# A change to a kernel

A Trainium2 kernel in Tile. Each change is traced through the code before it is run; then its result is given, and at the end why.

## The inputs

From the reference program:

~~~python
D_MODEL = 1024
BATCH = 1
SEQ = 512
DEPTH = 4
GRID_W = 64
CTX_LEN = 256
N_MIXERS = 3
HEAD_DIM = 64
WA_HEADS = D_MODEL // HEAD_DIM
WA_KV_HEADS = WA_HEADS // 4
WA_GROUP = WA_HEADS // WA_KV_HEADS
WINDOW = 128
BLOCK = 128
DA_HEADS = D_MODEL // (2 * HEAD_DIM)
D_FF = 128 * ((8 * D_MODEL // 3 + 127) // 128)
CONV_W = 3
ROPE_BASE = 10000.0
EPS = 1e-6
F32 = jnp.float32
kernel_name = "hybrid_interleaved_dit_trunk"
_drawn_inputs = setup_inputs
def setup_inputs(seed: int = 0) -> dict:
    key = jax.random.key(seed)
    ks = iter(jax.random.split(key, 256))
    def nrm(shape, scale):
        return jax.random.normal(next(ks), shape, F32) * scale
    def gain(n):
        return 1.0 + nrm((n,), 0.02)
    D = D_MODEL
    p = {}
    p["x"] = nrm((BATCH, SEQ, D), 1.0)
    p["c"] = nrm((BATCH, D), 1.0)
    p["ctx"] = nrm((BATCH, CTX_LEN, D), 1.0)
    p["c_ctx"] = nrm((D,), 1.0)
    for i in range(DEPTH):
        kind = i % N_MIXERS
        pre = "l%d_" % i
        p[pre + "ada_w"] = nrm((D, 6 * D), 0.5 * D ** -0.5)
        p[pre + "ada_b"] = nrm((6 * D,), 0.02)
        p[pre + "norm1"] = gain(D)
        p[pre + "norm2"] = gain(D)
        if kind == 0:
            p[pre + "sc_in"] = nrm((D, 3 * D), D ** -0.5)
            p[pre + "sc_conv"] = nrm((CONV_W, D), CONV_W ** -0.5)
            p[pre + "sc_out"] = nrm((D, D), D ** -0.5)
        elif kind == 1:
            p[pre + "wa_qkv"] = nrm((D, (WA_HEADS + 2 * WA_KV_HEADS) * HEAD_DIM), D ** -0.5)
            p[pre + "wa_qnorm"] = gain(HEAD_DIM)
            p[pre + "wa_knorm"] = gain(HEAD_DIM)
            p[pre + "wa_sink"] = nrm((WA_HEADS,), 0.5)
            p[pre + "wa_out"] = nrm((WA_HEADS * HEAD_DIM, D), (WA_HEADS * HEAD_DIM) ** -0.5)
        else:
            p[pre + "da_qkv"] = nrm((D, 3 * D), D ** -0.5)
            p[pre + "da_qnorm"] = gain(HEAD_DIM)
            p[pre + "da_knorm"] = gain(HEAD_DIM)
            p[pre + "da_lq1"] = nrm((HEAD_DIM,), 0.1)
            p[pre + "da_lk1"] = nrm((HEAD_DIM,), 0.1)
            p[pre + "da_lq2"] = nrm((HEAD_DIM,), 0.1)
            p[pre + "da_lk2"] = nrm((HEAD_DIM,), 0.1)
            p[pre + "da_subln"] = gain(2 * HEAD_DIM)
            p[pre + "da_out"] = nrm((D, D), D ** -0.5)
        p[pre + "ffn_up"] = nrm((D, 2 * D_FF), D ** -0.5)
        p[pre + "ffn_conv_w"] = nrm((CONV_W, D_FF), CONV_W ** -0.5)
        p[pre + "ffn_conv_b"] = nrm((D_FF,), 0.02)
        p[pre + "ffn_down"] = nrm((D_FF, D), D_FF ** -0.5)
    return p
def setup_inputs(seed=0):
    import zlib
    import numpy as np
    out = dict(_drawn_inputs(seed))
    spreads = {}
    factors = {'l0_norm1': 3.896,
     'l0_norm2': 8.0,
     'l0_ffn_conv_b': 8.0,
     'l1_ada_b': 2.936,
     'l1_norm1': 8.0,
     'l1_norm2': 8.0,
     'l1_wa_qnorm': 8.0,
     'l1_wa_knorm': 8.0,
     'l1_wa_sink': 8.0,
     'l1_ffn_conv_b': 24.05,
     'l2_norm1': 30.78,
     'l2_norm2': 22.522,
     'l2_da_qnorm': 39.249,
     'l2_da_knorm': 45.543,
     'l2_da_lq1': 16.773,
     'l2_da_lk1': 3.392,
     'l2_da_lq2': 64.0,
     'l2_da_lk2': 5.394,
     'l2_da_subln': 64.0,
     'l2_ffn_conv_b': 32.589,
     'l3_norm1': 5.43,
     'l3_norm2': 64.0,
     'l3_ffn_conv_b': 64.0}
    for name, (base, spread) in spreads.items():
        noise = np.random.default_rng([zlib.crc32(name.encode()), seed]).standard_normal(out[name].shape)
        drawn = base * np.exp(spread * noise) if base else spread * noise
        out[name] = jnp.asarray(drawn.astype(out[name].dtype))
    for name, factor in factors.items():
        out[name] = (out[name] * factor).astype(out[name].dtype)
    return out
~~~

## The kernel

This version passes the check below. Parts that the changes do not touch are left out, as marked.

~~~python
import math
from contextlib import ExitStack
from itertools import islice
import concourse.bass as bass
import concourse.tile as tile
from concourse import mybir
from concourse.masks import make_identity
F32 = mybir.dt.float32
F32R = mybir.dt.float32r
AF = mybir.ActivationFunctionType
ALU = mybir.AluOpType
AX = mybir.AxisListType
PSUM = bass.MemoryType.PSUM
P = 128
PRM = dict(res1=6, pg0=140, pg1=180, dir=2, wx=0, pin=0, plo=((), ()), nb=2, nl=4, lead=2, nadd='DDD', mid=(0, 0, 0), rope='PP', c1w=7, l1w=8, o1=16, s1=0, r1=6, pf0=17, pf1=33, vd1=7, ord=0, w2=12, o2=24, s2=7, v2=6, r2=8, res=2, kp=0, vp=18, t0=5, t1=4, t2=3, t3=3, ks='A', ksl='D', st='A', stl='P', qT2='A', oraw='A', qs='A', qsl='D', qT1='A', mh='A', ml='P', m='A', kT='A', vh='A', vl='P', comb='P')
KEEP = (2, 3, 4)
EARLY = (4, 5)
PADS = (32, 56)
XPAD = 48
D = 1024
KC = D // P
SEQ = 512
CTX = 256
TOK = SEQ + CTX
D_FF = 2816
NF = D_FF // P
DEPTH = 4
HD = 64
EPS = 1e-6
LAM_INIT = 0.8 - 0.6 * math.exp(-0.3 * 2)
LAT = (0, SEQ, 0)
H0, H1 = (0, SEQ // 2, 0), (0, SEQ // 2, SEQ // 2)
CTXS = (1, CTX, 0)
REGIONS = (CTXS, LAT)
OFF = {0: 0, 1: SEQ}
def parts_of(regions):
    return [q for r in regions for q in ((H0, H1) if r is LAT else (r,))]
GRP = 2
class Trunk:
    def __init__(self, tc, A, out, stop=None):
        self.tc, self.nc, self.A, self.out, self.stop = tc, tc.nc, A, out, stop
        self.xside = "left"
    def plan_weights(self):
        A = self.A
        w = []
        def pairs(n, up, down):
            for kind, c in self.pair_order(n):
                w.extend(up(c) if kind == "up" else [down[c]])
        for l in range(DEPTH):
            if l % 3 == 0:
                win = A[f"l{l}_sc_in"]
                pairs(KC, lambda c: [win[part * KC + c] for part in (1, 2, 0)], A[f"l{l}_sc_out"])
            elif l == 1:
                for grp in (2, 0, 1):
                    for kp in range(KC // 2):
                        w.append(A["l1_wa_qkv"][grp, kp])
                for c in range(KC):
                    w.append(A["l1_wa_out"][c])
            else:
                for grp in (2, 3, 0, 1, 4, 5):
                    for kp in range(KC // 2):
                        w.append(A["l2_da_qkv"][grp, kp])
                for c in range(KC):
                    w.append(A["l2_da_out"][c])
            wup = A[f"l{l}_ffn_up"]
            pairs(NF, lambda f: [wup[NF + f], wup[f]], A[f"l{l}_ffn_down"])
        self.wplan = w
        self.wlimit = len(w)
        self.wpos = 0
        self.wready = []
        self.rest = ()
        self.pin = 0
        self.wraw = []
        self.LA = 4
        self.LR = 7
        self.filler = []
    def _fetch(self, keep=False):
        i = len(self.wraw)
        raw = self.wpool.tile([P, D], F32, name=f"wr{i}", tag="wr", bufs=self.WR)
        dma = self.nc.sync.dma_start(raw, self.wplan[i])
        if keep or i < 4:
            self.tc.keep_in_program_order(dma)
        self.wraw.append(raw)
    def _split(self, keep=False):
        i = len(self.wready)
        raw = self.wraw[i]
        self.wready.append(self._halves(raw, i, keep or i in KEEP or self.pin > 0))
        self.pin -= 1
        self.wraw[i] = None
    def _halves(self, raw, i, keep=False):
        hi = self.wpool.tile([P, D], F32R, name=f"wh{i}", tag="wh", bufs=self.WS)
        lo = self.wpool.tile([P, D], F32R, name=f"wl{i}", tag="wl", bufs=self.WS)
        keep = self.tc.keep_in_program_order if keep else (lambda ins: ins)
        keep(self.nc.scalar.copy(hi, raw))
        keep(self.nc.vector.tensor_tensor(lo, raw, hi.bitcast(F32), ALU.subtract))
        return hi, lo
    def prefetch(self, n):
        for _ in range(n):
            if len(self.wready) < self.wpos + 5:
                self._split(True)
            self.wlimit = max(self.wlimit, len(self.wready))
            yield
    def get_w(self, src):
        i = self.wpos
        while len(self.wraw) < min(len(self.wplan), i + self.LR):
            self._fetch()
        while len(self.wready) < max(i + 1, min(self.wlimit, i + self.LA + 1)):
            self._split()
        assert self.wplan[i] is src or repr(self.wplan[i]) == repr(src)
        self.wpos += 1
        r = self.wready[i]
        self.wready[i] = None
        return r
    def ps(self, name):
        return self.pp.tile([P, 1024], F32, name=name, tag="ps", bufs=2)
    def pb(self, name):
        return self.pp.tile([P, 512], F32, name=name, tag="pb", bufs=4)
    def pt(self, name):
        return self.pp.tile([P, 512], F32, name=name, tag="pb", bufs=4)
    def small(self, n, name):
        return self.cp.tile([P, n], F32, name=name, tag=f"sm{n}", bufs=8)
    def ntmp(self, name, dt=F32):
        return self.cp.tile([P, SEQ], dt, name=name, tag="nt", bufs=4)
    def cpy(self, k, out, x):
        e = PRM[k]
        if e == "A":
            self.nc.scalar.copy(out, x)
        else:
            (self.nc.vector if e == "D" else self.nc.gpsimd).tensor_copy(out, x)
    def tt(self, k, out, a, b, op):
        (self.nc.vector if PRM[k] == "D" else self.nc.gpsimd).tensor_tensor(out, a, b, op)
    def mm3(self, ps, wh, wl, xh, xl, first, last):
        mm = self.nc.tensor.matmul
        mm(ps, wh, xh, start=first, stop=False)
        mm(ps, wh, xl, start=False, stop=False)
        mm(ps, wl, xh, start=False, stop=last)
    def tr(self, out, x):
        self.nc.tensor.transpose(out.bitcast(F32R), x, self.identr)
    def rstd(self, v, src, n, width):
        nc = self.nc
        nc.vector.tensor_scalar(v, src, 1.0 / width, EPS, ALU.mult, ALU.add)
        r = self.small(n, "rstd")
        nc.gpsimd.tensor_tensor(r, v, self.mhalf[:, :n], ALU.pow)
        return r
    def bcast_cols(self, ps, r, n):
        for t in range(n):
            self.nc.tensor.matmul(ps[:, t * P:(t + 1) * P], r[:, t:t + 1].to_broadcast([P, P]), self.ident,
                                  start=True, stop=True)
    def setup(self, es):
        tc, nc, A = self.tc, self.nc, self.A
        self.cp = cp = es.enter_context(tc.tile_pool(name="const", bufs=1))
        self.pp = es.enter_context(tc.tile_pool(name="psum", bufs=1, space=PSUM))
        self.WR, self.WS = 3, 5
        self.wpool = es.enter_context(tc.tile_pool(name="w", bufs=1))
        es.enter_context(tc.tile_pool(name="top", bufs=1, side="right")).tile([P, 56], F32, name="top")
        npk = self.A["pack"].shape[1]
        cp.tile([P, PADS[0]], F32, name="pad0")
        pk = cp.tile([P, -(-npk // 64) * 64 + 16], F32, name="pack")
        nc.sync.dma_start(pk[:, :npk], self.A["pack"])
        pos = 0
        def take(*dims):
            nonlocal pos
            n = math.prod(dims)
            v = pk[:, pos:pos + n]
            pos += n
            if len(dims) == 2:
                return v.rearrange("p (a b) -> p a b", b=dims[1])
            return v
        craw = take(KC, 2)
        self.cpair = cp.tile([P, KC, 2], F32, name="csilu")
        nc.scalar.activation(self.cpair, craw, AF.Silu)
        eye = self.ntmp("eye")[:, :P]
        make_identity(nc, eye)
        self.identr = cp.tile([P, P], F32R, name="identr")
        nc.vector.tensor_copy(self.identr, eye)
        self.ident = self.identr.bitcast(F32)
        self.ones = cp.tile([P, 2], F32, name="ones")
        nc.gpsimd.memset(self.ones, 1.0)
        self.mhalf = cp.tile([P, 16], F32, name="mhalf")
        nc.gpsimd.memset(self.mhalf, -0.5)
        self.ada_b = [take(6, KC) for _ in range(DEPTH)]
        self.g1 = [take(KC) for _ in range(DEPTH)]
        self.g2 = [take(KC) for _ in range(DEPTH)]
        self.fcw = [take(NF, 3) for _ in range(DEPTH)]
        self.fcb = [take(NF) for _ in range(DEPTH)]
        self.scw = {l: take(KC, 3) for l in (0, 3)}
        self.sink = take(16)
        self.subln = take(1)
        self.mods = {}
        for l in range(DEPTH):
            for s in ((0, 1) if l < 3 else (0,)):
                self.mods[l, s] = cp.tile([P, 6, KC], F32, name=f"mod{l}_{s}")
        hL = [cp.tile([P, SEQ], F32, name=f"hL{k}") for k in range(KC)]
        cp.tile([P, PADS[1]], F32, name="pad1")
        self.hC2 = [cp.tile([P, 2, CTX], F32, name=f"hC{k}") for k in range(KC // 2)]
        hC = [self.hC2[k // 2][:, k % 2, :] for k in range(KC)]
        self.h = {0: hL, 1: hC}
    def load_h(self):
        for k in range(KC):
            self.tc.keep_in_program_order(self.nc.sync.dma_start(self.h[1][k], self.A["ctx"][k]))
        for k in range(KC):
            self.tc.keep_in_program_order(self.nc.sync.dma_start(self.h[0][k], self.A["x"][k]))
    def ada_vecs(self, l, m):
        return (0, 1) if l < 2 or (l == 2 and m < 2) else (0,)
    def ada_first(self):
        nc = self.nc
        for j in range(KC):
            if j in EARLY:
                self._fetch(True)
                self._split()
            acc = self.pb(f"adaf{j}")
            for i in range(2):
                raw = self.first.tile([P, KC // 2, 2 * P], F32, name=f"adaf{j}_{i}", tag="raw", bufs=5)
                self.tc.keep_in_program_order(nc.sync.dma_start(raw, self.A["l0_ada_first"][j, i]))
                for k in range(KC // 2):
                    nc.tensor.matmul(acc[:, :2 * P], self.cwide[:, i * KC // 2 + k], raw[:, k],
                                     start=i + k == 0, stop=i * k == KC // 2 - 1)
            row = self.ntmp("adarow")[:, :2 * P]
            nc.scalar.copy(row, acc[:, :2 * P])
            for m in range(2):
                nc.tensor.transpose(acc[:, (2 + m) * P:(3 + m) * P], row[:, m * P:(m + 1) * P], self.ident)
            cols = acc[:, 2 * P:].rearrange("p (m v e) -> p m v e", m=2, v=2)[:, :, :, 0]
            md = self.first.tile([P, 2, 2], F32, name=f"md{j}", tag="md", bufs=KC)
            nc.vector.tensor_tensor(md, cols, self.ada_b[0][:, 0:2, j:j + 1].to_broadcast([P, 2, 2]), ALU.add)
            gs = self.first.tile([P, 2], F32, name=f"gs{j}", tag="gs", bufs=KC)
            nc.vector.scalar_tensor_tensor(gs, md[:, 1, :], 1.0, self.g1[0][:, j:j + 1].to_broadcast([P, 2]),
                                           ALU.add, ALU.mult)
            self.mods1.append((md[:, 0, :], gs))
            yield
    def ada_mod(self, l, m):
        nc = self.nc
        vecs = self.ada_vecs(l, m)
        acc = {v: self.adap.tile([P, D], F32, name=f"acc{l}_{m}_{v}", tag=f"acc{v}", bufs=2 - v) for v in vecs}
        raws = []
        def load(k):
            raw = self.adap.tile([P, D], F32, name=f"adaw{l}_{m}_{k}", tag="ar", bufs=2)
            keep(nc.sync.dma_start(raw, self.A[f"l{l}_ada_w"][k, m]))
            raws.append(raw)
        keep = self.tc.keep_in_program_order
        load(0)
        for k in range(KC):
            if k + 1 < KC:
                load(k + 1)
            yield
            raw = raws.pop(0)
            for v in vecs:
                c = self.cpair[:, k, v:v + 1]
                if k == 0:
                    keep(nc.scalar.activation(acc[v], raw, AF.Copy, scale=c))
                else:
                    keep(nc.vector.scalar_tensor_tensor(acc[v], raw, c, acc[v], ALU.mult, ALU.add))
        for v in reversed(vecs):
            nc.gpsimd.partition_all_reduce(acc[v], acc[v], P, bass.bass_isa.ReduceOp.add)
            i = (l * 6 + m) * 2 + v
            nc.gpsimd.dma_start(self.arow[i:i + 1, :], acc[v][0:1, :])
            col = self.small(KC, "acol")
            nc.gpsimd.dma_start(col, self.arow[i].rearrange("(k p) -> p k", p=P))
# ... lines 258 to 260 left out
    def ada_run(self, which):
        for l, m in which:
            yield from self.ada_mod(l, m)
    def tick(self, n):
        for _ in range(n):
            if next(self.ada, "end") == "end":
                break
    def norm_steps(self, l, s, second, first):
        nc = self.nc
        sid, T, off = s
# ... lines 271 to 276 left out
        def gain():
            nc.vector.scalar_tensor_tensor(gsc, mod[:, base + 1, :], 1.0, g, ALU.add, ALU.mult)
        if not first:
            gain()
        acc = self.ntmp("nacc")[:, :T]
        direct = 0 if first else PRM["dir"]
        sums = [acc]
        for k in range(KC):
            if k == 0:
                nc.scalar.activation(acc, h[0], AF.Square)
            elif k >= KC - direct:
                sq = self.ntmp("nsl")[:, :T]
                nc.scalar.activation(sq, h[k], AF.Square)
                sums.append(sq)
            else:
                sq = self.ntmp("nsq")[:, :T]
                nc.scalar.activation(sq, h[k], AF.Square)
                (nc.vector if first and PRM["nadd"][2 * off // SEQ if sid == 0 else 2] == "D" else nc.gpsimd).tensor_tensor(acc, acc, sq, ALU.add)
            yield
        yield
# ... lines 297 to 299 left out
        for t in range(nt):
            for i, x in enumerate(sums):
                nc.tensor.matmul(pst[:, t * P:t * P + 2], x[:, t * P:(t + 1) * P], self.ones[:, :2],
                                 start=i == 0, stop=i == len(sums) - 1)
        v = self.small(nt, "nv")
# ... lines 305 to 310 left out
        if whole not in self.xn_next:
            self.xn_next[whole] = [[xp.tile([P, whole[1]], F32R, name=f"x{x}{sid}_{k}", tag=f"x{x}{sid}", bufs=KC)
# ... lines 313 to 316 left out
        for k in range(KC):
            if first:
                t = self.first.tile([P, T], F32, name=f"nt{sid}_{off}_{k}", tag="nt", bufs=3 * KC)
# ... lines 320 to 322 left out
        for k, (hi, lo) in enumerate(xs):
            if first:
                sh, gk = [x[:, sid:sid + 1] for x in self.mods1[k]]
                t1 = ts[k]
                nc.scalar.activation(hi, t1, AF.Identity, bias=sh, scale=gk)
                nc.gpsimd.tensor_scalar(t1, t1, gk, 1.0, ALU.mult, ALU.mult)
            else:
                sh, gk = mod[:, base, k:k + 1], gsc[:, k:k + 1]
                t1 = self.cp.tile([P, T], F32, name="nt1", tag="n1", bufs=3)
                nc.vector.scalar_tensor_tensor(t1, h[k], gk, rb, ALU.mult, ALU.mult)
                nc.scalar.activation(hi, t1, AF.Identity, bias=sh)
            if not first and k in PRM["plo"][sid]:
                nc.scalar.activation(t1, t1, AF.Identity, bias=sh)
                nc.gpsimd.tensor_tensor(lo, t1, hi.bitcast(F32), ALU.subtract)
            else:
                nc.vector.scalar_tensor_tensor(lo, t1, sh, hi.bitcast(F32), ALU.add, ALU.subtract)
            if k % 2 or first:
                yield
    def project(self, src, xn, parts, name, acc=None, split=False):
        if acc is None:
            if split:
                out = {sid: self.pb(name) for sid, _, _ in parts}
            else:
                ps = self.ps(name)
                out = {0: ps[:, :SEQ], 1: ps[:, SEQ:TOK], "all": ps}
            acc = self.get_w(src), out
        (wh, wl), out = acc
        for s in parts:
            sid, T, off = s
            o = out[sid][:, off:off + T]
            for k in range(KC):
                xh, xl = xn[s][k]
                w = slice(k * P, (k + 1) * P)
                self.mm3(o, wh[:, w], wl[:, w], xh, xl, k == 0, k == KC - 1)
        return acc
    def phase_start(self, srcs, xn, regions):
        n = PRM["nb"] if len(regions) == 2 else PRM["nl"]
        self.pre = [self.project(src, xn, parts_of(regions)[:-1], f"pre{i}", split=i >= 2) for i, src in enumerate(srcs[:n])]
    def projected(self, src, xn, regions, name):
        parts = parts_of(regions)
        if self.pre:
            return self.project(src, xn, parts[-1:], name, self.pre.pop(0))[1]
        return self.project(src, xn, regions, name)[1]
# ... lines 366 to 380 left out
    def begin(self, s, first=False):
        if self.next is None or s not in parts_of(self.next[1]):
            return iter(())
        if self.xn_next is None:
            self.close_x()
            self.open_x()
            self.xn_next = {}
        return self.norm_steps(self.next[0], s, self.next[2], first)
    def boundary(self, seq, gate, before=()):
# ... lines 390 to 427 left out
    def fill(self, n):
        while n and self.filler:
            if next(self.filler[0], self) is self:
                self.filler.pop(0)
            else:
                n -= 1
    def pads(self, y, streams):
        self.gp = []
        y.tile([P, 48], F32, name="ypad")
        for i in range(2):
            g = y.tile([P, TOK + 16], F32, name=f"gp{i}")
            for col in (0, SEQ + 1, TOK + 2):
                self.nc.gpsimd.memset(g[:, col:col + 1], 0.0)
            self.gp.append(g)
    def taps(self, y, gp, w, b, n):
        nc = self.nc
        t = y.tile([P, TOK + 16], F32, name="cv", tag="cv", bufs=3)[:, :n]
        if b is None:
            nc.vector.tensor_scalar(t, gp[:, 1:1 + n], w[:, 1:2], 1.0, ALU.mult, ALU.mult)
        else:
            nc.vector.tensor_scalar(t, gp[:, 1:1 + n], w[:, 1:2], b, ALU.mult, ALU.add)
        nc.vector.scalar_tensor_tensor(t, gp[:, 0:n], w[:, 0:1], t, ALU.mult, ALU.add)
        nc.vector.scalar_tensor_tensor(t, gp[:, 2:2 + n], w[:, 2:3], t, ALU.mult, ALU.add)
        return t
    def unit(self, y, t, ps, streams):
        nc = self.nc
        W = sum(T for _, T, _ in streams)
        m = y.tile([P, TOK], F32, name="fm", tag="fm", bufs=2)
        for sid, T, _ in streams:
# ... lines 457 to 459 left out
        hi = y.tile([P, TOK], F32R, name="mh", tag="mh", bufs=2 * GRP)
        lo = y.tile([P, TOK], F32R, name="ml", tag="ml", bufs=2 * GRP)
        nc.scalar.copy(hi[:, :W], m[:, :W])
        nc.vector.tensor_tensor(lo[:, :W], m[:, :W], hi[:, :W].bitcast(F32), ALU.subtract)
        return {sid: (hi[:, OFF[sid]:OFF[sid] + T], lo[:, OFF[sid]:OFF[sid] + T]) for sid, T, _ in streams}
    def span(self, streams):
        return TOK + 1 if len(streams) == 2 else SEQ
    @staticmethod
    def pair_order(n):
        order = []
        for g in range(0, n - 2, GRP):
            order += [("up", c) for c in range(g, g + GRP)]
            if g:
                order += [("down", c) for c in range(g - GRP, g)]
        return order + [("up", n - 2), ("up", n - 1)] + [("down", c) for c in range(n - 4, n)]
    def pairs(self, n, up, rows, gate, streams, ticks):
        us = {}
        ws = []
        for kind, c in self.pair_order(n):
            if kind == "up":
# ... lines 480 to 482 left out
                continue
            if c == n - 4 and PRM["wx"]:
                self.wlimit = min(len(self.wplan), self.wpos + 4 + PRM["wx"])
            ws.append(self.get_w(rows[c]))
            if c < n - 4 and len(ws) == GRP:
# ... lines 488 to 494 left out
        self.wlimit = len(self.wplan)
        self.pin = PRM["pin"]
    def ffn(self, l, xn, streams, y, ticks=0):
        nc, A = self.nc, self.A
# ... lines 499 to 514 left out
    def conv_mixer(self, l, xn, streams, y, ticks=0):
        nc, A = self.nc, self.A
        n = self.span(streams)
        W = sum(T for _, T, _ in streams)
        win = A[f"l{l}_sc_in"]
        def up(c):
# ... lines 521 to 524 left out
            cs = y.tile([P, TOK], F32, name="cs", tag="fm", bufs=2)
# ... lines 526 to 535 left out
    def rope_table(self, l, which, yt):
        nc, A = self.nc, self.A
        if which == "q":
            g = self.cp.tile([P, 2, HD], F32, name=f"gain{l}q", tag="n1", bufs=3)
        else:
            g = yt.tile([P, 2, HD], F32, name=f"gain{l}k")
# ... lines 542 to 546 left out
        for i, name in enumerate(("cos", "sin")):
            if which == "q":
                t = self.cp.tile(n4, F32, name=f"{name}{l}q", tag="n1", bufs=3)
            else:
                t = yt.tile(n4, F32, name=f"{name}{l}k")
# ... lines 552 to 555 left out
    def qk_post(self, ps, n, tab, tt, out, y):
# ... lines 557 to 563 left out
        t0 = self.ntmp("pt0")[:, :n * HD]
# ... lines 565 to 571 left out
        u = y.tile([P, 512], F32, name="pu", tag="pt", bufs=self.PT)[:, :n * HD]
        nc.vector.tensor_tensor(u.rearrange("p (h d) -> p h d", d=HD), t0.rearrange("p (h d) -> p h d", d=HD),
                                gc[:, tt, None, :].to_broadcast(sh3), ALU.mult)
        w = y.tile([P, 512], F32, name="pw", tag="pt", bufs=self.PT)[:, :n * HD]
# ... lines 576 to 581 left out
        (nc.vector if PRM['rope'][self.rl] == 'D' else nc.gpsimd).tensor_tensor(out, u, w, ALU.add)
    def tok_x(self, xn, tt):
        s, o = ((H0, H1, CTXS)[tt // 2], tt % 2 * P)
        return [(xh[:, o:o + P], xl[:, o:o + P]) for xh, xl in xn[s]]
# ... lines 586 to 599 left out
    def window_gqa(self, xn):
        nc, A = self.nc, self.A
        yc = self.tc.tile_pool(name="y1", bufs=1, side=self.yside)
        y = yc.__enter__()
        NT = TOK // P
# ... lines 605 to 610 left out
        kT1 = {0: y.tile([P, 4, SEQ], F32R, name="kT1L"), 1: y.tile([P, 4, CTX], F32R, name="kT1C")}
        kT2 = {0: y.tile([P, 4, SEQ], F32R, name="kT2L"), 1: y.tile([P, 4, CTX], F32R, name="kT2C")}
        vs = [y.tile([P, 4, 2, HD], F32R, name=f"v{t}") for t in range(NT)]
        ytc = self.tc.tile_pool(name="yt1", bufs=1, side=self.yside)
# ... lines 615 to 617 left out
        def rope_tt(tt):
            return tt if tt < SEQ // P else None
        def post_kv(tt, ps):
# ... lines 621 to 623 left out
            kr = yt.tile([P, 512], F32, name="kr", tag="pt", bufs=self.PT)[:, :256]
            self.qk_post(ps[:, 0:256], 4, tabs["k"], rope_tt(tt), kr, yt)
            ks = yt.tile([P, 4, 2, HD], F32R, name="ks", tag="pt", bufs=self.PT)
            kl = yt.tile([P, 4, 2, HD], F32R, name="kl", tag="pt", bufs=self.PT)
# ... lines 628 to 642 left out
        yqc = self.tc.tile_pool(name="yq1", bufs=1, side=self.yside)
        yq = yqc.__enter__()
        qraw = [yq.tile([P, D], F32, name=f"qraw{t}") for t in range(NT)]
        ytc = self.tc.tile_pool(name="yt1q", bufs=1, side=self.yside)
        ytq = ytc.__enter__()
        for grp in range(2):
            def post_q(tt, ps, grp=grp):
                self.qk_post(ps, 8, tabs["q"], rope_tt(tt), qraw[tt][:, grp * 512:(grp + 1) * 512], ytq)
# ... lines 651 to 653 left out
        mc = self.tc.tile_pool(name="mid", bufs=1, side=self.xside)
        mp = mc.__enter__()
        xb = self.open_x()
        maskf = xb.tile([P, 2, P], F32, name="maskf", tag="P", bufs=10)
# ... lines 658 to 661 left out
        mask = xb.tile([P, 2, P], F32R, name="mask")
        nc.vector.tensor_copy(mask, maskf)
        sel = xb.tile([P, P], F32R, name="sel")
        sinkx = xb.tile([P, 64], F32R, name="sinkx")
# ... lines 666 to 675 left out
        xb.tile([P, XPAD], F32, name="xpad")
        def pre(j, tt):
            half = j % 2
            qs = self.ntmp("qs", F32R).rearrange("p (h e d) -> p h e d", e=2, d=HD)
            q3 = qraw[tt][:, j * 256:(j + 1) * 256].rearrange("p (h d) -> p h d", d=HD)
            self.cpy("qs", qs[:, :, half, :], q3)
            self.tt("qsl", qs[:, :, 1 - half, :], q3, qs[:, :, half, :].bitcast(F32), ALU.subtract)
            pt = self.pb("pqt")
            for i in range(4):
                self.tr(pt[:, i * P:(i + 1) * P], qs[:, i].rearrange("p a d -> p (a d)"))
            qT = self.ntmp("qT", F32R).rearrange("p (i t) -> p i t", i=4)
            self.cpy("qT1", qT, pt.rearrange("p (i t) -> p i t", i=4))
            return qT
        def keys_of(tt):
            if tt >= SEQ // P:
                return [4, 5], 0, 0
            b0, b1 = max(0, tt - 1), min(SEQ // P - 1, tt + 1)
            return list(range(b0, b1 + 1)) + [4, 5], b0, (b1 - b0 + 1) * P
        def scores(u):
# ... lines 695 to 703 left out
            for i in range(4):
# ... lines 705 to 720 left out
                p = xb.tile([P, 641], F32, name="pP", tag="P", bufs=10)[:, :nk + 1]
# ... lines 722 to 731 left out
        def values(u):
            pr, s, tt, j, first, last = units[u]
            plist = pls.pop(u)
            if first:
                mids[s] = [mp.tile([P, 4, 256], F32R, name=f"m{x}", tag=f"m{x}", bufs=2) for x in "hl"]
# ... lines 737 to 741 left out
            for n in range(len(keys) + 1):
                if n < len(keys):
# ... lines 744 to 746 left out
                    th = xb.tile([P, 512], F32R, name="aTh", tag="aT", bufs=4)
                    tl = xb.tile([P, 512], F32R, name="aTl", tag="aT", bufs=4)
# ... lines 749 to 752 left out
                if n:
                    vw = vs[keys[n - 1]][:, j].rearrange("p a d -> p (a d)")
                    for i, t in enumerate(ts.pop(0)):
                        nc.tensor.matmul(po, vw, t, start=n == 1 and i == 0, stop=n == len(keys) and i == 1)
                    yield
            o = tt % 2 * P
            m = self.ntmp("m").rearrange("p (c t) -> p c t", c=4)
            pv = po.rearrange("p (c t) -> p c t", c=4)
            self.cpy("m", m[hs], pv[HD:])
            nc.vector.tensor_tensor(m[hs], pv[:HD], m[hs], ALU.add)
            self.cpy("mh", mh[hs, :, o:o + P], m[hs])
            self.tt("ml", ml[hs, :, o:o + P], m[hs], mh[hs, :, o:o + P].bitcast(F32), ALU.subtract)
            if last:
                if pr not in ws:
                    ws[pr] = [self.get_w(A["l1_wa_out"][pr * 4 + c]) for c in range(4)]
                us = [{s: (mh[:, c, :], ml[:, c, :])} for c in range(4)]
                if pr and s is H0 and PRM["res1"]:
                    self.rest = self.down_steps(us, ws[pr], gate, [[s]], (self.pb,))
                    self.filler.append(islice(self.rest, KC - PRM["res1"]))
                elif pr == 0 or s is not H1:
                    self.filler.append(self.down_steps(us, ws[pr], gate, [[s]], (self.pb,)))
# ... lines 774 to 778 left out
        ORD = ["0C1", "C01"]
        ORD = [[{"C": C, "0": L0, "1": L1}[x] for x in o] for o in ORD]
# ... lines 781 to 787 left out
        for u, (pr, s, tt, j, first, last) in enumerate(units):
            w = PRM['c1w'] if s is CTXS else PRM['l1w']
            nk = len(keys_of(tt)[0])
            tasks.append((at, at + w, PRM['s1'], scores(u)))
            tasks.append((at + PRM['o1'], at + w + PRM['o1'] + PRM['vd1'], 2 * nk + 1, values(u)))
            at += w
        if PRM['pf1']:
            tasks.append((PRM['pf0'], PRM['pf1'], 4, self.prefetch(4)))
            tasks.append((PRM['pg0'], PRM['pg1'], 4, self.prefetch(4)))
        self.timeline(tasks, PRM['r1'] / 24)
        self.wlimit = len(self.wplan)
        self.fill(1000)
# ... lines 800 to 813 left out
    def diff_attn(self, xn):
        nc, A = self.nc, self.A
        yc = self.tc.tile_pool(name="y2", bufs=1, side=self.yside)
        y = yc.__enter__()
        NT = TOK // P
        self.PT, self.rl = 3, 1
        ytc = self.tc.tile_pool(name="yt2", bufs=1, side=self.yside)
        dr = self.tc.tile_pool(name="vsp", bufs=1, space=bass.MemoryType.DRAM)
        vsp = dr.__enter__().tile([2, 8, P, NT, P], F32R, name="vspill")
        nlam = y.tile([P, 64], F32, name="nlam")[:, :1]
        kT = [y.tile([P, 8, TOK], F32R, name=f"kT{grp}") for grp in range(2)]
        qraw = {}
        for t in range(4):
            qraw[0, t] = self.hC2[t].rearrange("p a t -> p (a t)")
            qraw[1, t] = y.tile([P, 512], F32, name=f"qraw1_{t}")
        yt = ytc.__enter__()
        tabs = {which: self.rope_table(2, which, yt) for which in "kq"}
        lq = yt.tile([P, 4, HD], F32, name="lq", tag="pt", bufs=self.PT)
        nc.sync.dma_start(lq, A["l2_lam"])
        lp = yt.tile([P, 2, HD], F32, name="lp", tag="pt", bufs=self.PT)
        nc.vector.tensor_tensor(lp, lq[:, 0:2, :], lq[:, 2:4, :], ALU.mult)
# ... lines 835 to 841 left out
        for grp in range(2):
            def post_k(tt, ps, grp=grp):
                kr = yt.tile([P, 512], F32, name="kr", tag="pt", bufs=self.PT)
                self.qk_post(ps, 8, tabs["k"], tt if tt < 4 else None, kr, yt)
                pt = self.ps("pkt")
                for g in range(2):
                    ks = yt.tile([P, 2, 4, HD], F32R, name="ks", tag="pt", bufs=self.PT)
                    k4 = kr[:, g * 256:g * 256 + 256].rearrange("p (h c d) -> p h c d", c=2, d=HD)
                    nc.scalar.copy(ks[:, :, 0::3, :], k4)
                    self.tt('ksl', ks[:, :, 1:3, :], k4, ks[:, :, 0::3, :].bitcast(F32), ALU.subtract)
                    for i in range(4):
                        self.tr(pt[:, (4 * g + i) * P:(4 * g + i + 1) * P],
                                ks[:, i // 2, 2 * (i % 2):2 * (i % 2) + 2].rearrange("p e d -> p (e d)"))
                nc.scalar.copy(kT[grp][:, :, tt * P:(tt + 1) * P], pt.rearrange("p (i t) -> p i t", t=P))
            self.tok_project([A["l2_da_qkv"][2 + grp, kp] for kp in range(4)], xn, tts, post_k)
        for grp in range(2):
            def post_q(tt, ps, grp=grp):
                self.qk_post(ps, 8, tabs["q"], tt, qraw[grp, tt], yt)
            self.tok_project([A["l2_da_qkv"][grp, kp] for kp in range(4)], xn, tts[:4], post_q)
        states = [dict() for _ in range(8)]
        def vprep(hd):
            states[hd]["v"] = []
            for i in range(2):
                v = xv.tile([P, NT, P], F32R, name="vhl"[::1 + i], tag="vhl", bufs=4)
                nc.gpsimd.dma_start(v, vsp[i, hd])
                states[hd]["v"].append(v)
            yield
        def qprep(hd, tt):
            st = xb.tile([P, 4, 2, HD], F32R, name="qst", tag="qst", bufs=2)
            qc = (hd % 4) * P
            q3 = qraw[hd // 4, tt][:, qc:qc + P].rearrange("p (c d) -> p c d", c=2)
            q4 = q3[:, :, None, :].to_broadcast([P, 2, 2, HD])
            self.cpy("st", st[:, 0:2], q4)
            self.tt("stl", st[:, 2:4], q4, st[:, 0:2].bitcast(F32), ALU.subtract)
            pt = self.pb("pqt")
            for c in range(4):
                self.tr(pt[:, c * P:(c + 1) * P], st[:, c].rearrange("p a d -> p (a d)"))
            qT = xb.tile([P, 4, P], F32R, name="qT", tag="qT", bufs=2)
            self.cpy("qT2", qT, pt.rearrange("p (c t) -> p c t", c=4))
            return qT
        def scores(v):
            hd, qp = divmod(v, 2)
            st = states[hd]
            if qp == 0:
                st["s0"] = self.small(4, "s0")
                st["oraw"] = self.ntmp("oraw")
            av = avs[v] = []
            s0 = st["s0"]
            qTs = {0: qprep(hd, 2 * qp)}
            yield
            for n in range(2):
                tt = 2 * qp + n
                qT = qTs.pop(n)
                s1 = self.small(1, "s1")
                sums = [s0[:, tt:tt + 1], s1]
                pts = []
                for c in range(2):
                    s = self.ps("psS")
                    for a, b in ((0, 512), (512, 768)):
                        kt = kT[hd // 4][:, 2 * (hd % 4) + c, a:b]
                        nc.tensor.matmul(s[:, a:b], qT[:, c, :], kt, start=True, stop=False)
                        nc.tensor.matmul(s[:, a:b], qT[:, 2 + c, :], kt, start=False, stop=True)
                    nm = self.small(1, "nm")
                    nc.vector.tensor_reduce(nm, s[:, :TOK], axis=AX.X, op=ALU.max, negate=True)
                    p = xb.tile([P, TOK], F32, name="pP", tag="P", bufs=6)
# ... lines 907 to 912 left out
                rs = self.small(1, "rs")
                nc.vector.reciprocal(rs, s1)
                nc.vector.scalar_tensor_tensor(rs, rs, nlam, s0[:, tt:tt + 1], ALU.mult, ALU.mult)
                nc.gpsimd.tensor_scalar(pts[1], pts[1], rs, 1.0, ALU.mult, ALU.mult)
                self.tt("comb", pts[0], pts[0], pts[1], ALU.add)
                av.append(pts[0])
        def values(v):
            hd, qp = divmod(v, 2)
            st, av = states[hd], avs.pop(v)
            (vh, vl), oraw = st["v"], st["oraw"]
            po = self.pb("pO")[:, :256]
            ts = []
            for n in range(0, NT + 2, 2):
                if n < NT:
                    pT = self.pt("pPT")
                    for b in range(2):
                        for i in range(2):
                            nc.tensor.transpose(pT[:, b * 256 + i * P:b * 256 + (i + 1) * P],
                                                av[i][:, (n + b) * P:(n + b + 1) * P], self.ident)
                    th = xb.tile([P, 2, 256], F32R, name="aTh", tag="aT", bufs=4)
                    tl = xb.tile([P, 2, 256], F32R, name="aTl", tag="aT", bufs=4)
                    pv = pT.rearrange("p (b t) -> p b t", b=2)
                    nc.scalar.copy(th, pv)
                    nc.vector.tensor_tensor(tl, pv, th.bitcast(F32), ALU.subtract)
                    ts.append((th, tl))
                    yield
                if n:
                    th, tl = ts.pop(0)
                    for b in range(2):
                        t = n - 2 + b
                        self.mm3(po, vh[:, t, :], vl[:, t, :], th[:, b, :], tl[:, b, :], t == 0, t == NT - 1)
                    yield
            self.cpy("oraw", oraw[:, qp * 256:(qp + 1) * 256], po)
            if v == 15:
                self.last_finish = finish(st)
            elif qp == 1:
                self.filler.append(finish(st))
                if hd % 2:
                    g = out_proj(hd)
                    self.filler.append(islice(g, 8 - PRM['res']) if hd == 5 else g)
                    if hd == 5:
                        self.rest = g
        def finish(st):
            oraw, s0 = st["oraw"], st["s0"]
            sq = self.ntmp("osq")
            nc.scalar.activation(sq, oraw, AF.Square)
            yield
            pss = self.pb("oss")
            for t in range(4):
                nc.tensor.matmul(pss[:, t * P:t * P + 2], sq[:, t * P:(t + 1) * P], self.ones, start=True, stop=True)
            e = self.small(4, "oe")
            nc.vector.scalar_tensor_tensor(e, s0, EPS, s0, ALU.mult, ALU.mult)
# ... lines 965 to 971 left out
            self.bcast_cols(pst, r, 4)
            on = self.ntmp("on")
            nc.vector.scalar_tensor_tensor(on, oraw, subg, pst, ALU.mult, ALU.mult)
            mh = mp.tile([P, SEQ], F32R, name="mh", tag="mh", bufs=3)
            ml = mp.tile([P, SEQ], F32R, name="ml", tag="ml", bufs=3)
            nc.scalar.copy(mh, on)
            nc.vector.tensor_tensor(ml, on, mh.bitcast(F32), ALU.subtract)
            us.append({0: (mh, ml)})
            yield
        gate = {0: self.mods[2, 0][:, 2, :]}
        avs, us = {}, []
        def out_proj(hd):
            ws = [self.get_w(A["l2_da_out"][hd - 1 + i]) for i in range(2)]
            yield from self.down_steps([us.pop(0), us.pop(0)], ws, gate, [[LAT]], (self.pb,))
        for grp in range(2):
            def post_v(tt, ps, grp=grp):
                p3 = ps.rearrange("p (h e) -> p h e", h=4)
                hl = [yt.tile([P, 4, P], F32R, name=f"v{x}", tag="pt", bufs=self.PT) for x in "hl"]
                nc.scalar.copy(hl[0], p3)
                nc.vector.tensor_tensor(hl[1], p3, hl[0].bitcast(F32), ALU.subtract)
                for x, v in zip((vsp[0], vsp[1]), hl):
                    nc.sync.dma_start(x[grp * 4:grp * 4 + 4, :, tt, :].rearrange("h p e -> p h e").bitcast(F32), v.bitcast(F32))
            self.tok_project([A["l2_da_qkv"][4 + grp, kp] for kp in range(4)], xn, tts, post_v)
        ytc.__exit__(None, None, None)
        self.close_x()
        mc = self.tc.tile_pool(name="mid", bufs=1, side=self.xside)
        mp = mc.__enter__()
        xb = self.open_x()
        vc = self.tc.tile_pool(name="v2", bufs=1, side=self.xside)
        xv = vc.__enter__()
        tasks = []
        off, W = PRM['o2'], PRM['w2']
        for v in range(16):
            tasks.append((W * v, W * v + W, PRM['s2'], scores(v)))
            tasks.append((W * v + off, W * v + W + off, PRM['v2'], values(v)))
        for hd in range(8):
            tasks.append((2 * W * hd + off - PRM['vp'], 2 * W * hd + off, 1, vprep(hd)))
        self.timeline(tasks, PRM['r2'] / 24)
        self.fill(1000)
        for _ in self.last_finish:
            next(self.rest, None)
        for _ in self.rest:
            pass
        self.last = us, [self.get_w(A["l2_da_out"][6 + i]) for i in range(2)]
        dr.__exit__(None, None, None)
        vc.__exit__(None, None, None)
        self.close_x()
        yc.__exit__(None, None, None)
        self.xside = self.yside
        self.boundary([(s, *self.last, True) for s in (H0, H1)], gate)
        mc.__exit__(None, None, None)
    def run(self):
        tc, nc = self.tc, self.nc
        es = ExitStack()
        self.setup(es)
        dp = es.enter_context(tc.tile_pool(name="arow", bufs=1, space=bass.MemoryType.DRAM))
        self.arow = dp.tile([12 * DEPTH, D], F32, name="adarows")
        self.plan_weights()
        adac = tc.tile_pool(name="ada", bufs=1, side=self.yside)
        self.adap = adac.__enter__()
        cw = self.adap.tile([P, KC, 2, P // 2], F32, name="cwide", tag="ar", bufs=2)
        nc.vector.tensor_copy(cw, self.cpair[:, :, :, None].to_broadcast([P, KC, 2, P // 2]))
        self.cwide = cw.rearrange("p k v e -> p k (v e)")
        stc = tc.tile_pool(name="first", bufs=1, side=self.yside)
        self.first = stc.__enter__()
        self.mods1 = []
        ada = self.ada_first()
        for _ in range(PRM['lead']):
            next(ada)
        self.load_h()
        self.xc = None
        self.xside = "left"
        self.xn_next = None
        self.next = (0, REGIONS, False)
        norms = [self.begin(s, True) for s in parts_of(REGIONS)]
        for i, nrm in enumerate(norms):
            for _ in range(PRM['mid'][i]):
                next(ada)
            while next(nrm) != "stats":
                pass
        for j in range(KC):
            if len(self.mods1) <= j:
                next(ada)
            for nrm in norms:
                next(nrm)
        for _ in ada:
            pass
        stc.__exit__(None, None, None)
        self.ada = self.ada_run([(0, m) for m in (2, 4, 3)])
        phases = [(0, REGIONS, False), (0, REGIONS, True), (1, REGIONS, False), (1, REGIONS, True),
                  (2, REGIONS, False), (2, (LAT,), True), (3, (LAT,), False), (3, (LAT,), True)]
        for i, (l, streams, second) in enumerate(phases):
            xn, self.xn_next = self.xn_next, None
            self.next = phases[i + 1] if i + 1 < len(phases) else None
            if l % 3 == 0 and not second:
                yc = tc.tile_pool(name=f"y{i}", bufs=1, side=self.yside)
                y = yc.__enter__()
                self.pads(y, streams)
                self.conv_mixer(l, xn, streams, y, ticks=PRM['t0'])
            elif not second:
                (self.window_gqa if l == 1 else self.diff_attn)(xn)
            else:
                if l % 3:
                    yc = tc.tile_pool(name=f"y{i}", bufs=1, side=self.yside)
# ... lines 1076 to 1079 left out
                if l in (1, 2):
                    adac = tc.tile_pool(name=f"ada{l}", bufs=1, side=self.yside)
                    self.adap = adac.__enter__()
                    self.ada = self.ada_run([(l + 1, m) for m in (1, 0, 2, 4, 3, 5)])
                self.ffn(l, xn, streams, y, ticks=PRM[f't{l + 1}'] if l < 3 else 3)
# ... lines 1085 to 1099 left out
        for k in range(KC):
            nc.sync.dma_start(self.out[k], self.h[0][k])
        if self.stop:
            for k in range(KC):
                nc.sync.dma_start(self.A["dbg"][k], self.h[1][k])
        es.close()
    def open_x(self):
        self.xc = self.tc.tile_pool(name="x", bufs=1, side=self.xside)
        self.xp = self.xc.__enter__()
        return self.xp
    def close_x(self):
        if self.xc is not None:
            self.xc.__exit__(None, None, None)
            self.xc = None
    @property
    def yside(self):
        return "right" if self.xside == "left" else "left"
    def done(self, name):
        return self.stop == name
def _layout(i):
# ... lines 1120 to 1122 left out
    C = np.ascontiguousarray
    def chan(v):
        return C(v.reshape(-1, P).T)
    a["x"] = C(f["x"][0].T.reshape(KC, P, SEQ))
    a["l0_ada_first"] = C(f["l0_ada_w"].reshape(2, KC // 2, P, 6, KC, P)[:, :, :, :2].transpose(4, 0, 2, 1, 3, 5).reshape(KC, 2, P, KC // 2, 2 * P))
    a["ctx"] = C(f["ctx"][0].T.reshape(KC, P, CTX))
    for l in range(DEPTH):
        p = f"l{l}_"
        a[p + "ada_w"] = C(f[p + "ada_w"].reshape(KC, P, 6, D).transpose(0, 2, 1, 3))
        def cols(w):
            return C(w.reshape(KC, P, -1, P).transpose(2, 1, 0, 3).reshape(-1, P, D))
        def rows(w):
            return C(w.reshape(-1, P, D))
        def groups(w):
            return C(w.reshape(KC // 2, 2, P, -1, 512).transpose(3, 0, 2, 1, 4).reshape(-1, KC // 2, P, D))
        a[p + "ffn_up"] = cols(f[p + "ffn_up"])
        a[p + "ffn_down"] = rows(f[p + "ffn_down"])
        if l % 3 == 0:
            a[p + "sc_in"] = cols(f[p + "sc_in"])
            a[p + "sc_out"] = rows(f[p + "sc_out"])
            continue
# ... lines 1144 to 1149 left out
    def taps(w):
        return w.reshape(3, -1, P).transpose(2, 1, 0)
    def rep(v):
        return np.broadcast_to(v, (P,) + v.shape)
    def gain(g):
        return rep(np.stack([g, g.reshape(2, 2, HD // 4)[:, ::-1].reshape(HD)]))
    L = range(DEPTH)
# ... lines 1157 to 1176 left out
def kernel(**inputs):
# ... lines 1178 to 1182 left out
    A = {k: nc.dram_tensor(k, v.shape, mybir.dt.from_np(v.dtype), kind="ExternalInput").ap() for k, v in arrays.items()}
    out = nc.dram_tensor("out", (KC, P, SEQ), F32, kind="ExternalOutput").ap()
# ... lines 1185 to 1190 left out
~~~

## The check

Each version is built for the chip and then run in the instruction-level simulator with its race detector on. The run must end, and the outputs must be finite and agree with the reference within bounds. A version can fail by a data race, a semaphore race, a deadlock, NaN or inf, wrong values, a read of memory that it has not written, or a refusal by the build. The simulator fills memory that was never written with NaN and refuses most reads of bytes that still belong to an earlier tile. Tile gives a tile its slot at its first write; tiles of one tag take their slots in the order in which the code first writes them, while other ready work may be reordered; a deadlock over slots is found when the kernel is built. The race detector takes semaphore waits and drains, with what follows from them, as order. Queue order serves between TensorE's matmuls and transposes, except in the row-tile case below; on another engine it does not order a compute instruction's write after an earlier compute instruction's read, whatever the distance. It also counts as data races, when nothing orders them, two engines on one PSUM bank and 32-partition quadrant, reads included; two matmuls from different row tiles of one tiling mode into one bank and quadrant; and two Pool instructions in which different Q7 cores both read or both write the same 16 partitions, the cores being counted from each operand's start partition. A wait on an engine's compute instruction covers its earlier compute instructions. Most reads of SBUF or PSUM bytes last written under another tensor's name are refused, padding included.

## Change 1, to the kernel above

~~~diff
--- before.py
+++ after.py
@@ -12,9 +12,10 @@
 AX = mybir.AxisListType
 PSUM = bass.MemoryType.PSUM
 P = 128
-PRM = dict(res1=6, pg0=140, pg1=180, dir=2, wx=0, pin=0, plo=((), ()), nb=2, nl=4, lead=2, nadd='DDD', mid=(0, 0, 0), rope='PP', c1w=7, l1w=8, o1=16, s1=0, r1=6, pf0=17, pf1=33, vd1=7, ord=0, w2=12, o2=24, s2=7, v2=6, r2=8, res=2, kp=0, vp=18, t0=5, t1=4, t2=3, t3=3, ks='A', ksl='D', st='A', stl='P', qT2='A', oraw='A', qs='A', qsl='D', qT1='A', mh='A', ml='P', m='A', kT='A', vh='A', vl='P', comb='P')
+PRM = dict(res1=6, pg0=140, pg1=180, dir=2, wx=0, pin=0, plo=((), ()), nb=2, nl=4, lead=4, nadd='DDD', mid=(0, 0, 0), rope='PP', c1w=7, l1w=8, o1=16, s1=0, r1=6, pf0=17, pf1=33, vd1=7, ord=0, w2=12, o2=24, s2=7, v2=6, r2=8, res=2, kp=0, vp=18, t0=5, t1=4, t2=3, t3=3, ks='A', ksl='D', st='A', stl='P', qT2='A', oraw='A', qs='A', qsl='D', qT1='A', mh='A', ml='P', m='A', kT='A', vh='A', vl='P', comb='P')
 KEEP = (2, 3, 4)
 EARLY = (4, 5)
+LOADS = {0: [(1, "ctx", range(8))], 1: [(0, "x", range(2))], 2: [(0, "x", range(2, 5))], 3: [(0, "x", range(5, 8))]}
 PADS = (32, 56)
 XPAD = 48
 D = 1024
@@ -195,11 +196,10 @@
         self.hC2 = [cp.tile([P, 2, CTX], F32, name=f"hC{k}") for k in range(KC // 2)]
         hC = [self.hC2[k // 2][:, k % 2, :] for k in range(KC)]
         self.h = {0: hL, 1: hC}
-    def load_h(self):
-        for k in range(KC):
-            self.tc.keep_in_program_order(self.nc.sync.dma_start(self.h[1][k], self.A["ctx"][k]))
-        for k in range(KC):
-            self.tc.keep_in_program_order(self.nc.sync.dma_start(self.h[0][k], self.A["x"][k]))
+    def load_h(self, j):
+        for sid, name, ks in LOADS.get(j, ()):
+            for k in ks:
+                self.tc.keep_in_program_order(self.nc.sync.dma_start(self.h[sid][k], self.A[name][k]))
     def ada_vecs(self, l, m):
         return (0, 1) if l < 2 or (l == 2 and m < 2) else (0,)
     def ada_first(self):
@@ -209,17 +209,17 @@
                 self._fetch(True)
                 self._split()
             acc = self.pb(f"adaf{j}")
+            raws = []
             for i in range(2):
                 raw = self.first.tile([P, KC // 2, 2 * P], F32, name=f"adaf{j}_{i}", tag="raw", bufs=5)
                 self.tc.keep_in_program_order(nc.sync.dma_start(raw, self.A["l0_ada_first"][j, i]))
-                for k in range(KC // 2):
-                    nc.tensor.matmul(acc[:, :2 * P], self.cwide[:, i * KC // 2 + k], raw[:, k],
-                                     start=i + k == 0, stop=i * k == KC // 2 - 1)
-            row = self.ntmp("adarow")[:, :2 * P]
-            nc.scalar.copy(row, acc[:, :2 * P])
+                raws.append(raw)
+            self.load_h(j)
             for m in range(2):
-                nc.tensor.transpose(acc[:, (2 + m) * P:(3 + m) * P], row[:, m * P:(m + 1) * P], self.ident)
-            cols = acc[:, 2 * P:].rearrange("p (m v e) -> p m v e", m=2, v=2)[:, :, :, 0]
+                for k in range(KC):
+                    nc.tensor.matmul(acc[:, 2 * m:2 * m + 2], raws[k // (KC // 2)][:, k % (KC // 2), m * P:(m + 1) * P],
+                                     self.cpair[:, k, :], start=k == 0, stop=k == KC - 1)
+            cols = acc[:, :4].rearrange("p (m v) -> p m v", m=2)
             md = self.first.tile([P, 2, 2], F32, name=f"md{j}", tag="md", bufs=KC)
             nc.vector.tensor_tensor(md, cols, self.ada_b[0][:, 0:2, j:j + 1].to_broadcast([P, 2, 2]), ALU.add)
             gs = self.first.tile([P, 2], F32, name=f"gs{j}", tag="gs", bufs=KC)
@@ -1029,16 +1029,12 @@
         self.plan_weights()
         adac = tc.tile_pool(name="ada", bufs=1, side=self.yside)
         self.adap = adac.__enter__()
-        cw = self.adap.tile([P, KC, 2, P // 2], F32, name="cwide", tag="ar", bufs=2)
-        nc.vector.tensor_copy(cw, self.cpair[:, :, :, None].to_broadcast([P, KC, 2, P // 2]))
-        self.cwide = cw.rearrange("p k v e -> p k (v e)")
         stc = tc.tile_pool(name="first", bufs=1, side=self.yside)
         self.first = stc.__enter__()
         self.mods1 = []
         ada = self.ada_first()
         for _ in range(PRM['lead']):
             next(ada)
-        self.load_h()
         self.xc = None
         self.xside = "left"
         self.xn_next = None
~~~

### Trace

1. The hunks in order.
   - `PRM['lead']` goes from 2 to 4, and a new dict `LOADS` is added.
   - `load_h` takes `j` and issues only the h loads listed for `j`.
   - In `ada_first`, both `raw` DMAs of a trip are issued before any matmul, and `self.load_h(j)` follows them. The matmul operands swap: `raw` becomes stationary, `self.cpair[:, k, :]` moving, and the output is `acc[:, 2*m:2*m+2]`. The `adarow` copy and the two transposes go, and `cols` becomes `acc[:, :4]`.
   - In `run`, the `cwide` tile (tag `ar`) and its copy go, as does the single `load_h()` call.

2. Coverage of the loads. `LOADS[0]` gives ctx 0..7, `LOADS[1]` x 0,1, `LOADS[2]` x 2,3,4 and `LOADS[3]` x 5,6,7. All sixteen `h[sid][k]` are written once. Could a norm read `h` before its DMA exists in program order? `for _ in range(PRM['lead']): next(ada)` runs j=0..3, since each `next` ends at the `yield` after `mods1.append`. Only then are `norms` created and stepped. With lead still 2, x 2..7 would have come too late; with 4 they do not. Later trips j=4..7 get `()` from `LOADS.get`. Closed by `lead=4`.

3. Matmul shapes. `raw` is [128, 4, 256] F32, so `raws[k // 4][:, k % 4, m*P:(m+1)*P]` is [128,128], stationary. `cpair[:, k, :]` is [128,2], moving. The result is 128 partitions × 2 columns in fp32, 8 bytes at byte offset 0 or 8, inside one bank. For m=0, k=0: `raws[0][:,0,0:128]`; k=4: `raws[1][:,0,0:128]`; m=1, k=7: `raws[1][:,3,128:256]`. All are in range. Both operands lie in SBUF with dtype F32 on each side, and the output is in PSUM, as TensorE requires. K is 128 throughout, so no row tiles arise.

4. Meaning of the numbers. `_layout` transposes to (j, i, p, k4, m, e), so column m*128+e of `raw` is output channel j*128+e of vector m, and input channel (4i+k4)*128+p sits on partition p. The matmul yields out[e, v] = sum over p of raw[p, e]·c[p, v]. Summed over k=0..7 this is the full dot product of 1024 terms. Previously `cwide` repeated each v 64 times, the result had v on partitions, and the transpose plus `[:, :, :, 0]` picked one copy per v. The new column 2m+v carries the same value, now in fp32 without the row copy. `acc[:, :4].rearrange("p (m v) -> p m v", m=2)` is [P,2,2], matching `md` and the broadcast of `ada_b`. Partition e agrees with `ada_b[0][:, 0:2, j:j+1]`. The only PSUM tensor input of that VectorE instruction is `cols`.

5. Accumulation flags. m=0 runs k=0 (start) through k=7 (stop) on columns 0:2; m=1 then starts on columns 2:4 of the same bank. Does the second start spoil the first sum? The Trainium skill's PSUM page says a first matmul clears the bank's written bits and not the data, so a finished group keeps its values. The order matters, though: m=1, k=0..3 needs only `raws[0]`, while m=0, k=4..7 needs `raws[1]`. Could the scheduler issue the m=1 start in between, making m=0, k=4 overwrite? The two touch one tensor in one bank, and Tile's bank-level tracking gives two TensorE instructions in one bank queue order. The skill's TensorE page has matmuls start and complete in program order. So m=1 begins after m=0, k=7, which also agrees with `pst` in `norm_steps`, where several multi-matmul groups on different columns run one after another. Closed.

6. `raw` slots, five of them. Writes go raw0,1 (j=0), 2,3 (j=1), 4,5 (j=2), 6,7 (j=3), and so on to 15. The kept queue on sync is: pack, raw0, raw1, ctx×8, raw2, raw3, x0, x1, raw4, raw5, x2..4, raw6, raw7, x5..7, then wr0, raw8, raw9. raw5 needs raw0's slot, whose last reader is now m=1, k=3 of j=0, placed after m=0, k=7, which needs raw1. Both are ahead of raw5 in the queue, so no cycle forms. raw6 waits on raw1 (j=0, m=1, k=7). raw7 waits on raw2, whose last reader needs raw3, already issued. At the end raw15 waits on raw10 (j=5), and raw11 was issued before it. In general trip j waits on trips j-2 and j-3 only, and a trip never waits on itself.

7. PSUM slots. adaf0..adaf3 take the four `pb` slots. Each is released by its `md` add, which needs that trip's matmuls and pack data. The next user of the tag is either norm statistics (those lines are left out) or adaf4; neither is required by adaf0..3. The trips formerly placed among the norm steps, 2 and 3, now sit ahead of them, and trips 4..7 stay where they were. No slot is held across more work than before.

8. `nt` slots of the const pool, four. `adarow` is gone, `eye` is released after `identr`, and three norm accumulators plus one square make four. Pressure falls.

9. Removed `cwide`. Its tag `ar` was [P,1024], the same size as `adaw`, so the `ada` pool does not grow. The first `ar` write is now in `ada_mod`, after `first` is closed; its readers follow `keep(nc.sync.dma_start(raw, ...))`. The only printed readers of `self.cwide` were the replaced matmuls. `cpair` is a const tile fully written by the Silu before any matmul, and nothing overwrites it. The ACT→TensorE dependency on it is a tracked one, in place of the former VectorE→TensorE dependency.

10. Unwritten PSUM or collisions. The VectorE add reads columns 0..3 only, all four written. It waits for the last matmul of the bank, and other `acc` tiles lie in other banks. The next owner of that bank waits for the add. The block removed from ScalarE and TensorE leaves no hand-written wait behind, as Tile generates them.

11. `md` and `gs` have eight buffers for eight trips, so holding four before the norms costs nothing. In the mixing loop, `if len(self.mods1) <= j` calls `ada` at j=4..7, and `mods1[k]` exists when each norm step reaches k, as before. Trip 4 still does `_fetch(True)` and `_split()`, after all the x loads on sync.

12. Weighing. No fault was followed to a failure. The riskiest new access is the second start in the same bank at `acc[:, 2:4]`, closed by TensorE's in-bank queue order with the m loop outermost. The remaining doubt lies in the left-out norm lines and in the `pb` order. The forecast is that the version should pass.

Verdict before the run: it passes the check (chance of passing: 88 in 100).

### Result

The version passed the check. It also gave the right result on a Trainium2 chip.

## Why change 1 passed

A near version read memory that it had not written, or went out of bounds:

~~~text
RuntimeError: Attempt to read data for sbuf tensor hL2_93 (id: 21) accessed memory that's uninitialized
~~~

From that version to this one:

~~~diff
--- before.py
+++ after.py
@@ -13,5 +13,5 @@
 PSUM = bass.MemoryType.PSUM
 P = 128
-PRM = dict(res1=6, pg0=140, pg1=180, dir=2, wx=0, pin=0, plo=((), ()), nb=2, nl=4, lead=2, nadd='DDD', mid=(0, 0, 0), rope='PP', c1w=7, l1w=8, o1=16, s1=0, r1=6, pf0=17, pf1=33, vd1=7, ord=0, w2=12, o2=24, s2=7, v2=6, r2=8, res=2, kp=0, vp=18, t0=5, t1=4, t2=3, t3=3, ks='A', ksl='D', st='A', stl='P', qT2='A', oraw='A', qs='A', qsl='D', qT1='A', mh='A', ml='P', m='A', kT='A', vh='A', vl='P', comb='P')
+PRM = dict(res1=6, pg0=140, pg1=180, dir=2, wx=0, pin=0, plo=((), ()), nb=2, nl=4, lead=4, nadd='DDD', mid=(0, 0, 0), rope='PP', c1w=7, l1w=8, o1=16, s1=0, r1=6, pf0=17, pf1=33, vd1=7, ord=0, w2=12, o2=24, s2=7, v2=6, r2=8, res=2, kp=0, vp=18, t0=5, t1=4, t2=3, t3=3, ks='A', ksl='D', st='A', stl='P', qT2='A', oraw='A', qs='A', qsl='D', qT1='A', mh='A', ml='P', m='A', kT='A', vh='A', vl='P', comb='P')
 KEEP = (2, 3, 4)
 EARLY = (4, 5)
~~~

The place most easily broken is the new tie between `ada_first` trips and the h loads. `LOADS` puts x 2 to 4 in trip 2 and x 5 to 7 in trip 3, while the norms read every `h[k]` in `while next(nrm) != "stats"`, before the loop that pulls further trips. `lead=4` runs trips 0 to 3 first, so all 16 loads precede those reads in the code.

The near version differs only in `lead=2`. Only ctx and x 0 and 1 were then loaded. The context norm passes, and the first half's norm reaches `nc.scalar.activation(sq, h[k], AF.Square)` at k=2. That matches the refused read of `hL2_93`. The rule comes from the message and the code: Tile can order a read only after a write the code has already issued. The old `load_h()` before the norms protected this at `lead=2`.

The swapped matmul also holds. Columns `2 * m:2 * m + 2` carry both vectors, and the m=1 start clears written bits in the bank, not data, as the Trainium skill's PSUM page says. By then the m=0 group, all eight k, has finished, because m is the outer loop and matmuls complete in order.

The trace in hindsight. The forecast was right, and step 2 decided it: it counted the four lead trips and said that at lead 2 "x 2..7 would have come too late", which the near run confirms at x 2. Step 6 writes "The kept queue on sync is: pack, raw0": the pack DMA is a bare `nc.sync.dma_start(pk[:, :npk], self.A["pack"])` with no `keep_in_program_order` of its own; the calls to it begin at raw0. Its slot counts hold: raw5 follows raw0, raw15 follows raw10. The pass settles the doubts about the left-out norm lines and the `pb` order in step 7, and the bank order in step 5 as far as the simulator shows; the right result on the chip supports the latter too.

To carry over. When loads move from one block into the steps of a generator, count how many steps run before the first reader and match that against the table that spreads the loads. When two accumulation groups share a bank, check that the first ends before the second starts.
